# A change to a kernel

A Trainium2 kernel in raw Bass. Each change is traced through the code before it is run; then its result is given, and at the end why.

## The inputs

From the reference program:

~~~python
D_MODEL = 1024
BATCH = 1
SEQ = 512
DEPTH = 2
D_MIX = D_MODEL
N_DIRS = 2
DN_HEADS = 4
DN_DK = 128
DN_DV = 128
DN_KEY = DN_HEADS * DN_DK
DN_VAL = DN_HEADS * DN_DV
DN_CONV = 5
DN_CHUNK = 64
HY_WIDTH = D_MIX - DN_VAL
HY_ORDER = 2
HY_SHORT = 3
HY_EMB = 33
HY_FILTER_HIDDEN = 64
HY_DIRS = 2
HY_FAST_DECAY_PCT = 0.3
HY_SLOW_DECAY_PCT = 1.5
HY_DECAY_TARGET = 1e-2
D_FF = 2816
RMS_EPS = 1e-6
_O_Q = DN_KEY
_O_K = 2 * DN_KEY
_O_V = _O_K + DN_VAL
_O_Z = _O_V + DN_VAL
_O_B = _O_Z + N_DIRS * DN_HEADS
_O_A = _O_B + N_DIRS * DN_HEADS
D_IN = _O_A + 3 * HY_WIDTH
IN_SPLITS = (_O_Q, _O_K, _O_V, _O_Z, _O_B, _O_A)
N_MIXERS = 2
N_ATTN_LAYERS = (DEPTH + 1) // 2
N_POOL_LAYERS = DEPTH // 2
GRID_W = 64
EPS = 1e-6
HEAD_DIM = 64
N_HEADS = D_MODEL // HEAD_DIM
N_KV_HEADS = 4
GQA_GROUP = N_HEADS // N_KV_HEADS
Q_BLOCK = 128
ROPE_THETA = 10000.0
ROPE_PAIRS = HEAD_DIM // 4
QKV_DIM = (N_HEADS + 2 * N_KV_HEADS) * HEAD_DIM
POOL_WINDOWS = (2, 4, 8, 16)
MEM_LEN = 256
def setup_inputs(seed=0):
    out = dict(first_inputs(seed))
    for name, value in second_inputs(seed + 1).items():
        if name != "x":
            out[name + "_2"] = value
    return out
def setup_inputs(seed=0):
    import zlib
    import numpy as np
    out = dict(_drawn_inputs(seed))
    spreads = {}
    factors = {'ffn1_norm': 2.858,
     'dn_norm': 4.247,
     'hy_f_freq': 7.313,
     'hy_norm': 2.939,
     'ffn2_norm': 4.752,
     'attn_norm_2': 5.619,
     'attn_q_gain_2': 8.0,
     'attn_k_gain_2': 8.0,
     'xattn_norm_2': 7.494,
     'mem_norm_2': 5.213,
     'ffn_conv_b_2': 8.218,
     'pool_norm_2': 2.741,
     'pool_scale_2': 2.694,
     'ffn_norm_2': 3.156}
    for name, (base, spread) in spreads.items():
        noise = np.random.default_rng([zlib.crc32(name.encode()), seed]).standard_normal(out[name].shape)
        drawn = base * np.exp(spread * noise) if base else spread * noise
        out[name] = __import__('jax').numpy.asarray(drawn.astype(out[name].dtype))
    for name, factor in factors.items():
        out[name] = (out[name] * factor).astype(out[name].dtype)
    return out
~~~

## The kernel

This version passes the check below. Parts that the changes do not touch are left out, as marked.

~~~python
import math
from contextlib import ExitStack, contextmanager
import numpy as np
import concourse.bass as bass
from concourse import mybir
F32 = mybir.dt.float32
F32R = mybir.dt.float32r
ACT = mybir.ActivationFunctionType
ALU = mybir.AluOpType
AXIS = mybir.AxisListType
P = 128
T = 512
D = 1024
DEPTH = 2
KD = D // P
# ... lines 16 to 18 left out
HEADS = 4
DIRS = 2
DN_CONV = 5
HY = 512
HYT = HY // P
ORDERS = 2
# ... lines 25 to 28 left out
A_HEADS, A_KV, A_DIM = 16, 4, 64
# ... lines 30 to 32 left out
POOL_WINDOWS = (2, 4, 8, 16)
# ... lines 34 to 43 left out
C2_CONV = 40
N_COLS2 = C2_CONV + NF * 2 * 4
# ... lines 46 to 61 stand in the diff
            self.made[what] = self.sems.enter_context(self.nc.semaphore(f"{self.name}_{what}"))
# ... lines 63 to 88 stand in the diff
    def sem(self, what):
        return self.stage.sem(self.prefix + what)
class Steps:
    def __init__(self, eng, sem):
        self.eng, self.sem, self.count, self.base = eng, sem, 0, 0
    def then_wait(self, ins):
        ins.then_inc(self.sem, 1)
        self.count += 1
        self.eng.wait_ge(self.sem, self.base + self.count)
    @contextmanager
    def loop(self, i, turns, per_turn):
        before, self.base, self.count = self.base + self.count, self.base + self.count + i * per_turn, 0
# ... lines 101 to 109 left out
def product3(nc, out, w_hi, w_lo, x_hi, x_lo, start, stop, on=False):
    nc.tensor.matmul(out, w_hi, x_hi, start=start, stop=False, skip_group_check=on)
# ... lines 112 to 119 stand in the diff
    def __init__(self, nc, ctx, m, name, src, first, slots=(0, 1), kind=None, ahead=AHEAD):
        self.nc, self.m, self.src, self.first, self.slots, self.kind = nc, m, src, first, slots, kind
        self.ahead = ahead
        self.loaded = [ctx.enter_context(nc.semaphore(f"{name}_early{slot}")) for slot in range(2)]
        self.more = [ctx.enter_context(nc.semaphore(f"{name}_more{slot}")) for slot in range(2)] \
            if kind == "heads" else None
    def load(self, sp, S, turns=None):
        for slot in self.slots:
# ... lines 128 to 130 left out
    def load_more(self, sp, S):
        for slot in range(2):
            sp.wait_ge(S.sem("next_split"), slot + 1)
            sp.dma_start(self.m.w_raw[:, slot, :], self.src[self.first + 2 + slot]).then_inc(self.more[slot], 16)
    def split_act(self, act, S, used=None, slot=0):
# ... lines 136 to 140 left out
    def split_dve(self, dve, S, slot=0):
        dve.wait_ge(S.sem("next_hi"), slot + 1)
        self.nc.vector.tensor_tensor(self.m.w_lo[:, slot, :], self.m.w_raw[:, slot, :],
                                     self.m.w_hi[:, slot, :].bitcast(F32), ALU.subtract)\
            .then_inc(S.sem("next_split"), 1)
    def second_act(self, act, S, used=None):
        if self.kind in ("pairs", "rows"):
            self.split_act(act, S, used, 1)
    def second_dve(self, dve, S):
        if self.kind in ("pairs", "rows"):
            self.split_dve(dve, S, 1)
    def products(self, pe, S, mean=None):
# ... lines 153 to 193 stand in the diff
        for slot in range(2):
            S.made[f"w_early{slot}"] = early.loaded[slot]
            if early.more is not None:
                S.made[f"w_loaded{slot}"] = early.more[slot]
    def loads(self, sp, S, src, first, turns, base, width=UNIT):
# ... lines 199 to 203 left out
    def begin_act(self, act, nc, S):
        act.sem_inc(S.sem("w_hi0"), 1)
        if self.early.kind is not None:
            act.sem_inc(S.sem("w_hi1"), 1)
            return
        act.wait_ge(self.early.loaded[1], 16)
        nc.scalar.activation(self.hi[:, 1, :], self.raw[:, 1, :], ACT.Copy).then_inc(S.sem("w_hi1"), 1)
    def begin_dve(self, dve, nc, S):
        dve.sem_inc(S.sem("w_split0"), 1)
        if self.early.kind is not None:
            dve.sem_inc(S.sem("w_split1"), 1)
        else:
            self.split_dve(dve, nc, S, 1, 0)
    def split_act(self, act, nc, S, slot, turn, width=UNIT):
# ... lines 218 to 220 left out
    def split_dve(self, dve, nc, S, slot, turn, width=UNIT):
# ... lines 222 to 229 left out
    last = nc.vector.tensor_tensor(m.ssq[:, :], m.ssq[:, :], m.sq[:, :], ALU.add)
# ... lines 231 to 234 left out
def mean_square(nc, m):
    return nc.tensor.matmul(m.bank[7][:, :], m.mean[:, :], m.ssq[:, :], start=True, stop=True)
def root_act(act, nc, m, S):
    nc.scalar.activation(m.root[:, :], m.bank[7][:, :], ACT.Sqrt, bias=m.eps[:, 0:1]).then_inc(S.sem("rms"), 1)
def inverse_dve(dve, nc, m, S, steps, clear=True):
    dve.wait_ge(S.sem("rms"), 1)
    refine_rsqrt(nc, steps, m.rb[:, :], m.root[:, :], m.bank[7][:, :], m.sq[:, :])
    if clear:
        steps.then_wait(nc.vector.memset(m.ssq[:, :], 0.0))
# ... lines 244 to 249 left out
def hidden_act(act, nc, m, S, d, gain):
    act.wait_ge(S.sem("x_new"), d + 1)
    nc.scalar.activation(m.h_hi[:, d, :], m.x[:, d, :], ACT.Copy, scale=gain(d)).then_inc(S.sem("next_h_hi"), 1)
def hidden_dve(dve, nc, m, S, d, gain):
    dve.wait_ge(S.sem("next_h_hi"), d + 1)
    nc.vector.scalar_tensor_tensor(m.h_lo[:, d, :], m.x[:, d, :], gain(d), m.h_hi[:, d, :].bitcast(F32),
                                   op0=ALU.mult, op1=ALU.subtract).then_inc(S.sem("next_h"), 1)
def residual_dve(dve, nc, m, S, steps, d, psum, scale, gain, free=None):
# ... lines 258 to 260 left out
    if free is not None:
        dve.sem_inc(free, 1)
# ... lines 263 to 268 left out
def pair_pe(pe, nc, m, S, ring, i, base, x_tiles, first=None, free="pair_free", after=None, bank=0, slots=(0, 1)):
    for slot in slots:
        if first is None:
            pe.wait_ge(S.sem(f"w_split{slot}"), i + base + 1)
            pe.wait_ge(S.sem(f"{free}{slot}"), i + base + 1)
        begun = first == "out" or (first == "heads" and slot == 0)
        left = range(KD // 2) if first == "out" else range(HEADS_AHEAD, KD) if begun else range(KD)
        for j, k in [(j, k) for k in range(ring.early.ahead, KD) for j in range(2)] if first == "pairs" and slot == 0 else \
                [(j, k) for j in range(2) for k in left]:
            w_hi, w_lo = ring.tile(slot, j * KD + k)
            last = product3(nc, m.bank[bank + 2 * slot + j][:, :], w_hi, w_lo, *x_tiles(k),
                            start=(k == 0 and not begun), stop=(k == left[-1]))
            if k == left[-1]:
# ... lines 282 to 284 left out
def free_banks(dve, S, free="pair_free"):
    for slot in range(2):
# ... lines 287 to 293 stand in the diff
            if early.more is None:
# ... lines 295 to 297 left out
        def _(pe):
            if renorm is not None:
                mean_square(nc, m).then_inc(S.sem("mean_square"), 1)
# ... lines 301 to 305 left out
        def _(act):
            ring.begin_act(act, nc, S)
            if renorm is not None:
                act.wait_ge(S.sem("mean_square"), 1)
# ... lines 310 to 345 left out
def gated_ffn(nc, m, early, name, w_pair, pair_first, w_down, down_first, scale, own_gain, gain, then, inner=None):
# ... lines 347 to 349 left out
    begun = PLAIN // 2
# ... lines 351 to 357 stand in the diff
        a_hi = S.sb("act_hi", [P, NF, T], F32R)
# ... lines 359 to 396 left out
        def _(pe):
# ... lines 398 to 400 left out
            def summed(n):
# ... lines 402 to 408 left out
            def seven(s, k):
# ... lines 410 to 416 left out
                product(c, *part(t1), summed(0)).then_inc(done, 1)
                pe.wait_ge(S.sem(f"w_split{s}"), k + begun + 1)
                pe.wait_ge(copied, 4 * k + 1)
                product(a, t24_hi[s][:, 0, :], t24_lo[s][:, 0, :], summed(1), start=False).then_inc(done, 1)
# ... lines 421 to 434 left out
            def down(d, b, i, split=False):
                pe.wait_ge(S.sem(f"down_free{b}"), i + 1)
                for slot in range(2):
                    pe.wait_ge(S.sem(f"w_split{slot}"), d + turns + 1)
                    for k in range(half):
# ... lines 440 to 442 left out
                        w_hi, w_lo = ring.tile(slot, k)
# ... lines 444 to 557 left out
        def _(dve):
# ... lines 559 to 723 left out
            steps.then_wait(nc.vector.memset(m.ssq[:, :], 0.0))
# ... lines 725 to 748 left out
def conv_ffn(nc, m, early, name, w_pair, pair_first, w_down, down_first, scale, own_gain, gain, then, conv_column, band_src):
# ... lines 750 to 752 left out
    begun = CONV_PLAIN // 2
# ... lines 754 to 760 stand in the diff
        a_hi = S.sb("act_hi", [P, NF, T], F32R)
# ... lines 762 to 765 left out
        conv_s = m.normed
# ... lines 767 to 804 left out
        def _(pe):
# ... lines 806 to 808 left out
            def summed(n):
# ... lines 810 to 842 left out
            def down(d, b, i, split=False):
                pe.wait_ge(S.sem(f"down_free{b}"), i + 1)
                for slot in range(2):
                    pe.wait_ge(S.sem(f"w_split{slot}"), d + turns + 1)
                    for k in range(half):
# ... lines 848 to 850 left out
                        w_hi, w_lo = ring.tile(slot, k)
# ... lines 852 to 994 left out
        def _(dve):
# ... lines 996 to 1008 left out
            def taps(slot, i, j):
# ... lines 1010 to 1188 left out
def o_region(nc, ctx, m, name):
    m.o_at = (nc.sbuf_base + 31) // 32 * 32
    assert m.o_at % GRID == 0, m.o_at
    m.o_hi = ctx.enter_context(nc.sbuf_tensor(f"{name}_o_hi", [P, KD, T], F32R))
    m.o_lo = ctx.enter_context(nc.sbuf_tensor(f"{name}_o_lo", [P, KD, T], F32R))
class Places:
    def __init__(self, nc, m, name):
        self.nc, self.name, self.at, self.end = nc, name, m.o_at, m.o_at + 2 * KD * T * 4
# ... lines 1197 to 1204 left out
def token_squares_pe(nc, m, ssq, at):
    for t in range(TT):
        last = nc.tensor.matmul(m.bank[7][:, at + t:at + t + 1], ssq[:, t * P:(t + 1) * P], m.inv_d[:, 0:1],
                                start=True, stop=True)
    return last
# ... lines 1210 to 1214 left out
def rows_pe(pe, nc, m, S, ring, turn, banks, x_tile, tiles, waits=None, ahead=0):
    for slot in range(2):
        pe.wait_ge(S.sem(f"w_split{slot}"), turn + 1)
        for t, k4 in [(t, k4) for k4 in range(4) for t in range(tiles)] if slot == 0 else \
# ... lines 1219 to 1226 left out
            w_lo = ring.lo[:, slot, k4 * T:(k4 + 1) * T]
# ... lines 1228 to 1230 left out
            if k4 == 3:
                last.then_inc(S.sem(f"rows{slot}"), 1)
def attention(nc, m, io, early, gain, out_early, then):
# ... lines 1234 to 1245 left out
    def moved_then(i):
        j = PAIRS - 1 if i == A_HEADS + 2 else (i - 5) // 2
# ... lines 1248 to 1254 stand in the diff
            k_s = S.sb("k_s", [P, A_KV, T], F32R)
# ... lines 1256 to 1305 left out
            def _(pe):
                def rows(c, t, slot, first=0, end=4):
                    bank = row_bank(c, t)
                    for k4 in range(first, end):
                        k = 4 * slot + k4
                        tokens, w = slice(t * P, (t + 1) * P), slice(k4 * T, (k4 + 1) * T)
                        last = product3(nc, bank[:, :], m.h_hi[:, k, tokens], m.h_lo[:, k, tokens], ring.hi[:, slot, w],
                                        ring.lo[:, slot, w], start=(k == 0), stop=(k == KD - 1))
                    if end == 4:
                        last.then_inc(S.sem(f"rows{slot}"), 1)
# ... lines 1316 to 1369 left out
                        pe.wait_ge(S.sem("summed"), u - 1)
# ... lines 1371 to 1394 left out
                        pe.wait_ge(S.sem("o_lo"), pair - 1)
# ... lines 1396 to 1422 left out
            def _(act):
                def row_square(n):
# ... lines 1425 to 1430 left out
                    if c == 0:
                        values = row_bank(c, t)[:, 256:512].rearrange("p (k d) -> p k d", k=A_KV)
# ... lines 1433 to 1490 left out
                def summed(h, t):
# ... lines 1492 to 1494 left out
                    nc.scalar.activation(bank[:, :], bank[:, :], ACT.Exp, bias=least[:, u:u + 1], scale=-1.0, accum_out=total[:, u:u + 1]).then_inc(S.sem("summed"), 1)
                def made(h, st):
# ... lines 1497 to 1530 left out
                        act.wait_ge(S.sem("summed"), TT * i + TT)
# ... lines 1532 to 1584 left out
            def _(dve):
# ... lines 1586 to 1682 left out
                for i in range(LAST):
# ... lines 1684 to 1698 left out
                    if (j := moved_then(i)) is not None:
                        dve.wait_ge(S.sem("weighed"), 2 * TT * (j + 1))
                        nc.vector.tensor_copy(m.o_hi[:, j, :], m.bank[6 + j % 2][:, :]).then_inc(S.sem("o_hi"), 1)
                        dve.wait_ge(S.sem("o_hi"), j + 1)
                        nc.vector.tensor_tensor(m.o_lo[:, j, :], m.bank[6 + j % 2][:, :], m.o_hi[:, j, :].bitcast(F32),
                                                ALU.subtract).then_inc(S.sem("o_lo"), 1)
# ... lines 1705 to 1716 left out
def cross_attention(nc, m, io, i, early, gain, out_early, then):
    scale = float(X_DIM) ** -0.5
    mem_gain = column2(m, i, C2_MEM)
    H_T = lambda k: (m.h_hi[:, k, :], m.h_lo[:, k, :])
    with ExitStack() as ctx:
        def sb(name, shape, dtype=F32):
            return ctx.enter_context(nc.sbuf_tensor(f"x{i}_{name}", shape, dtype))
        o_region(nc, ctx, m, f"x{i}")
        q_at = (nc.sbuf_base + 31) // 32 * 32
        q_t = sb("q_t", [P, KD, T])
# ... lines 1727 to 1733 stand in the diff
            mem_hi = place("mem_hi", [P, KD, MEM], F32R)
            lo_at = place.at
# ... lines 1736 to 1762 left out
            def _(pe):
# ... lines 1764 to 1770 stand in the diff
                                        start=(k == 0), stop=(k == KD - 1))
                        if k == KD - 1:
                            last.then_inc(S.sem(f"tiles{slot}"), 1)
                tiles(0, 0, T, H_T, first=True)
                tiles(0, 1, T, H_T)
                if i == 0:
                    pe.wait_ge(S.sem("mem_squares"), 1)
                    token_squares_pe(nc, m, mssq, 0).then_inc(mnorm.sem("mean_square"), 1)
# ... lines 1779 to 1816 left out
                def values(h):
                    pe.wait_ge(S.sem("turned_lo"), 2 * h + 2)
                    for c in range(2):
                        if h == 1:
                            pe.wait_ge(S.sem("o_lo"), c + 1)
                        elif h == 2:
                            pe.wait_ge(S.sem("exp_done"), TT * (h + 1))
                        elif h == 3:
                            pe.wait_ge(S.sem("o_lo"), 2 + c + 1)
                        for st in range(MT):
                            d = slice(h * X_DIM + c * P, h * X_DIM + (c + 1) * P)
                            last = product3(nc, value_bank(h, c)[:, :], v_hi[:, st, d], v_lo[:, st, d],
                                            prob_t[:, h % 2, st, :], prob_t_lo[:, h, st, :],
                                            start=(st == 0), stop=(st == MT - 1))
                        last.then_inc(S.sem("o_done"), 1)
# ... lines 1832 to 1846 left out
                values(1)
                values(2)
                turn_weights(3)
                for j in range(2):
# ... lines 1851 to 1859 stand in the diff
                    for j in range(2):
                        act.wait_ge(S.sem(f"tiles{slot}"), 2 * (turn - 2) + j + 1)
# ... lines 1862 to 1879 left out
                def outputs(h):
                    for c in range(2):
                        act.wait_ge(S.sem("o_done"), 2 * h + c + 1)
                        nc.scalar.activation(m.o_hi[:, 2 * h + c, :], value_bank(h, c)[:, :], ACT.Copy)\
                            .then_inc(S.sem("o_hi"), 1)
                def split_next(turn, slot):
                    act.wait_ge(S.sem(f"tiles{slot}"), 2 * turn + 2)
# ... lines 1887 to 1894 left out
                if i == 0:
                    act.wait_ge(mnorm.sem("mean_square"), 1)
                    token_root_act(act, nc, m, mnorm)
                split_next(1, 0)
                for k in range(KD):
                    act.wait_ge(mnorm.sem("normed"), k + 1)
                    nc.scalar.activation(mem_hi[:, k, :], m.normed[:, k % 2, 0:MEM], ACT.Copy)\
                        .then_inc(mnorm.sem("h_hi"), 1)
                split_next(1, 1)
                for c in range(2):
                    for slot in range(2):
                        act.wait_ge(S.sem(f"rows{slot}"), MT * (c + 1))
# ... lines 1907 to 1916 left out
                out_early.split_act(act, S, (S.sem("tiles0"), 8))
                move_keys(5, 1)
                turned_out(0)
                out_early.split_act(act, S, (S.sem("tiles1"), 8), 1)
# ... lines 1921 to 1931 left out
            def _(dve):
# ... lines 1933 to 1960 left out
                    dve.wait_ge(mnorm.sem("h_hi"), k + 1)
# ... lines 1962 to 1968 left out
                        .then_inc(mnorm.sem("normed"), 1)
# ... lines 1970 to 2005 left out
                def rests(h):
                    for c in range(2):
                        dve.wait_ge(S.sem("o_hi"), 2 * h + c + 1)
                        nc.vector.tensor_tensor(m.o_lo[:, 2 * h + c, :], value_bank(h, c)[:, :],
                                                m.o_hi[:, 2 * h + c, :].bitcast(F32), ALU.subtract)\
                            .then_inc(S.sem("o_lo"), 1)
# ... lines 2012 to 2044 left out
def pool_map_pe(nc, m, g):
    for t in range(TT):
        out = mapped_tile(m, g, t)
        tokens = slice(t * P, (t + 1) * P)
        for c in range(2):
            w = slice((2 * g + c) * 2 * P, (2 * g + c + 1) * 2 * P)
            last = product3(nc, out, m.h_hi[:, 2 * g + c, tokens], m.h_lo[:, 2 * g + c, tokens],
                            m.w_hi[:, 0, w], m.w_lo[:, 0, w], start=(c == 0), stop=(c == 1))
# ... lines 2053 to 2059 stand in the diff
        rows = S.sb("rows", [P, len(POOL_WINDOWS), TT, 2 * P])
        groups = len(POOL_WINDOWS)
# ... lines 2062 to 2066 left out
        def _(pe):
# ... lines 2068 to 2071 left out
            def windowed(g):
                pe.wait_ge(S.sem("scaled"), TT * (g + 1))
                for j in range(2):
# ... lines 2075 to 2079 left out
                    for a, b, blocks in pool_segments():
                        for t in blocks:
                            at = a - (t * P - REACH)
                            last = nc.tensor.matmul(m.bank[WINDOWED[d % 3]][:, a:b], rows[:, g, t, j * P:(j + 1) * P],
                                                    band[:, g, t, at:at + b - a], start=(t == blocks[0]),
                                                    stop=(t == blocks[-1]))
                    last.then_inc(S.sem("windowed"), 1)
# ... lines 2087 to 2094 stand in the diff
            for g in range(groups):
# ... lines 2096 to 2102 left out
        def _(act):
            token_root_act(act, nc, m, S)
            act.wait_ge(S.sem("inverted"), 1)
            def scaled(g):
                act.wait_ge(S.sem("mapped"), g + 1)
                for t in range(TT):
                    nc.scalar.activation(rows[:, g, t, :], mapped_tile(m, g, t), ACT.Copy, scale=m.rinv[:, t:t + 1]).then_inc(S.sem("scaled"), 1)
            def finish(d):
                act.wait_ge(S.sem("mapped"), min(groups, d // 2 + 1))
                hidden_act(act, nc, m, S, d, gain)
                if d >= 2:
                    act.wait_ge(S.sem("summed"), d - 1)
                nc.scalar.activation(m.normed[:, d % 2, :], m.x[:, d, :], ACT.Square).then_inc(S.sem("squared"), 1)
# ... lines 2116 to 2126 left out
        def _(dve):
# ... lines 2128 to 2130 left out
            dve.sem_inc(S.sem("inverted"), 1)
            steps.then_wait(nc.vector.memset(m.ssq[:, :], 0.0))
# ... lines 2133 to 2141 left out
            then.second_dve(dve, S)
SINES = (16, 20, 24)
# ... lines 2144 to 2150 stand in the diff
        ba = place("ba", [P, KD * 16])
        ba_parts = place("ba_parts", [P, KD, 32], F32R)
# ... lines 2153 to 2158 left out
        values = gate_values(nc, m, S, gates, L)
# ... lines 2160 to 2181 left out
        def _(pe):
# ... lines 2183 to 2201 left out
            for k in range(KD):
                h_hi, h_lo = h_tile(k)
# ... lines 2204 to 2226 left out
            for n in range(4):
                pe.wait_ge(S.sem("folded_value"), n // 2 + 1)
                for c in range(HYT):
                    last = nc.tensor.transpose(m.bank[4 + n][:, c * P:(c + 1) * P],
# ... lines 2231 to 2237 stand in the diff
            ring.begin_act(act, nc, S)
# ... lines 2239 to 2400 left out
        for to, beta in ((gates.beta_r, gates.beta), (gates.beta_r2, gates.beta_r)):
# ... lines 2402 to 2471 left out
def delta_places(nc, m, L):
    def tile(ap):
        return ap.rearrange("p (h n) -> p h n", h=HEADS)
    made = {("state", 0): tile(m.normed[:, 0, :]), ("state", 1): tile(m.normed[:, 1, :]), ("y", 0): tile(m.sq[:, :]),
# ... lines 2476 to 2483 left out
    free = [m.w_raw_at + i * T * 4 for i in range(2 * UNIT // T)]
# ... lines 2485 to 2490 left out
def first_turn(nc, m, gates, made, qkv_t):
# ... lines 2492 to 2494 left out
        b.ahead, b.chunk = m.bank[6 + l], (0, TT - 1)[l]
# ... lines 2496 to 2523 left out
    def pe_keys(pe, S):
        for l, b in enumerate(lanes):
# ... lines 2526 to 2542 stand in the diff
            return S.sb(name, shape), at
        table = S.sb("dft", [P, DFT_COLS])
        spec, spec_at = placed("spec", [P, ORDERS, 2, TT, HY])
# ... lines 2546 to 2558 left out
        rows = over("rows", [P, ORDERS, TT, HY], m.hy_at, HYT * T * 4)
# ... lines 2560 to 2581 left out
        def _(pe):
# ... lines 2583 to 2593 left out
            def taps(n):
# ... lines 2595 to 2601 left out
                last.then_inc(S.sem("taps"), 1)
# ... lines 2603 to 2636 left out
            pe.sem_inc(S.sem("taps"), 1)
# ... lines 2638 to 2669 left out
                    pe.wait_ge(S.sem("spectrum_out"), 8)
                forward(1, f)
# ... lines 2672 to 2678 stand in the diff
                if i == 0:
                    act.wait_ge(S.sem("turned_back"), 1)
                act.wait_ge(S.sem("rows_turned"), max(4, i + 1))
                nc.scalar.activation(rows[:, n // TT - 1, n % TT, :], turned_bank(i)[:, :], ACT.Copy)\
# ... lines 2683 to 2704 left out
        def _(dve):
            steps = Steps(dve, S.sem("dve_steps"))
            def combine(n):
                o, t = n // TT, n % TT
                dve.wait_ge(S.sem("taps"), n + 1)
# ... lines 2710 to 2779 left out
            turn0.dve_steps(dve, S)
            gated(1, 0)
            turn0.dve_gaps(dve, S)
# ... lines 2783 to 2789 stand in the diff
        junk = nc.alloc_sbuf_tensor_at(f"delta{L}_junk", [P, T], F32, offset=m.o_at + HYT * T * 4)
# ... lines 2791 to 2815 left out
        def sem(what, l):
            return S.sem(f"{what}{l}")
        def piece_bank(b, which, n):
            return b.ahead if n or which is None else b.bank[which]
        def kept(what, l, n):
            if n < TT // 2:
                return sem(what + "_kept", l), n + KEPT[0].count(what + "_kept"), made[what + "_kept", n, l][:, :, :]
# ... lines 2823 to 2835 left out
        mean, rms, rinv, rtmp = (t[:, 0:2 * HEADS].rearrange("p (c h) -> p c h", h=HEADS)
# ... lines 2837 to 2856 left out
        def _(pe):
# ... lines 2858 to 2929 left out
                last.then_inc(S.sem("mean_square"), 1)
# ... lines 2931 to 2948 left out
            for n in range(TT):
# ... lines 2950 to 3027 left out
                for l, b in enumerate(lanes):
# ... lines 3029 to 3035 left out
                    for h in range(HEADS):
# ... lines 3037 to 3039 left out
                        last = nc.tensor.matmul(o, b.v_new[:, h, :], b.attn[n % 2][:, h, :], start=(n == 0), stop=True)
# ... lines 3041 to 3044 left out
                        last.then_inc(sem("o_done", l), 1)
# ... lines 3046 to 3052 stand in the diff
        @S.block.scalar
        def _(act):
            def wait(what, l, n):
                if made_by(what, n):
                    act.wait_ge(sem(what, l), made_by(what, n))
# ... lines 3058 to 3094 left out
            def keep(what, n, done, bank):
                for l, b in enumerate(lanes if n < TT // 2 else ()):
                    if done is not None:
                        act.wait_ge(sem(done, l), made_by(done, n))
                    move(made[what, n, l], bank(b)).then_inc(sem(what, l), 1)
# ... lines 3100 to 3134 left out
                nc.scalar.activation(m.o_hi[:, 0:HEADS, t], z_t[:, :, t], ACT.Copy).then_inc(sem("o_hi", l), 1)
# ... lines 3136 to 3211 left out
                        .then_inc(sem("attn", l), 1)
# ... lines 3213 to 3282 left out
                dve.wait_ge(S.sem("mean_square"), n - TT + 3)
# ... lines 3284 to 3304 left out
                dve.wait_ge(sem("o_hi", l), n - TT + 3)
# ... lines 3306 to 3371 left out
def persistent(nc, ctx):
    m = Group()
    def sb(name, shape, dtype=F32):
        return ctx.enter_context(nc.sbuf_tensor(name, shape, dtype))
# ... lines 3376 to 3388 left out
    m.normed = sb("normed", [P, 2, T])
    m.ssq = sb("ssq", [P, T])
# ... lines 3391 to 3396 left out
    m.mean = sb("mean", [P, P])
# ... lines 3398 to 3410 left out
    m.w_lo = top("w_lo", [P, 2, UNIT], F32R)
    m.w_lo_at = at
    m.w_hi = top("w_hi", [P, 2, UNIT], F32R)
    m.h_lo = top("hidden_lo", [P, KD, T], F32R)
    m.h_hi = top("hidden_hi", [P, KD, T], F32R)
    m.arena_end = at
    m.added, m.added_count = ctx.enter_context(nc.semaphore("conv_added")), 0
    m.band_loaded = ctx.enter_context(nc.semaphore("band_loaded"))
    m.bank = [ctx.enter_context(nc.psum_tensor(f"bank{b}", [P, T], F32)) for b in range(8)]
# ... lines 3420 to 3424 left out
    return lambda k: m.cols[:, at + k:at + k + 1]
# ... lines 3426 to 3432 stand in the diff
            v = ap.rearrange("p (j k) -> p j k", j=2)
            return [v[:, :, h * T:(h + 1) * T] for h in range(2)]
        raw, hi, lo = (halves(w[:, 0, :]) for w in (m.w_raw, m.w_hi, m.w_lo))
# ... lines 3436 to 3460 left out
        def _(pool):
            steps = Steps(pool, S.sem("pool_steps"))
            nc.gpsimd.memset(m.eps[:, :], EPS).then_inc(S.sem("eps_made"), 1)
            nc.gpsimd.memset(m.mean[:, :], 1.0 / D).then_inc(S.sem("mean_made"), 1)
# ... lines 3465 to 3476 left out
        def _(act):
            act.wait_ge(S.sem("eps_made"), 1)
            nc.scalar.activation(m.rtmp[:, 0:1], m.eps[:, :], ACT.Sqrt)
            def tile(k):
                if k % 2 == 0:
                    act.wait_ge(S.sem(f"x_loaded{k // 2}"), 16)
                nc.scalar.activation(m.h_hi[:, k, :], m.x[:, k, :], ACT.Copy, scale=gain(k)).then_inc(S.sem("next_h_hi"), 1)
# ... lines 3484 to 3501 left out
        def _(dve):
            steps = Steps(dve, S.sem("dve_steps"))
            nc.vector.memset(m.ssq[:, :], 0.0).then_inc(S.sem("zeros"), 1)
# ... lines 3505 to 3510 left out
            weights_rest(0).then_inc(S.sem("next_split"), 1)
# ... lines 3512 to 3521 left out
            steps.then_wait(nc.vector.tensor_tensor(m.ssq[:, :], m.ssq[:, :], m.sq[:, :], ALU.add))
            dve.wait_ge(S.sem("four_added"), 1)
            nc.vector.tensor_tensor(m.ssq[:, :], m.ssq[:, :], pairs[:, 2, :], ALU.add).then_inc(S.sem("squares"), 1)
            then.second_dve(dve, S)
            dve.wait_ge(S.sem("consts"), 48)
            first = DEPTH * N_COLS + C2_MIX
# ... lines 3528 to 3534 stand in the diff
            for k in [*range(own - 2), own, own - 2, own - 1, *range(own + 1, KD)]:
# ... lines 3536 to 3569 left out
def mixer(nc, m, io, L, early, gain, out_early, then):
    with ExitStack() as ctx:
        def sb(name, shape):
            return ctx.enter_context(nc.sbuf_tensor(f"mix{L}_" + name, shape, F32))
# ... lines 3574 to 3577 left out
        gates.sum, gates.last, gates.to_end = sb("sum", [P, TT, 8]), sb("last", [P, TT, 8]), sb("to_end", [P, TT, 8])
# ... lines 3579 to 3581 left out
        gates.mean, gates.hy = sb("mean", [P, 2 * HEADS]), sb("hy", [P, 4, TT])
# ... lines 3583 to 3585 left out
        with ExitStack() as inner:
# ... lines 3587 to 3590 left out
            made = delta_places(nc, m, L)
            taps = (nc.alloc_sbuf_tensor_at(f"mix{L}_taps_w", [P, 2, ORDERS * HY], F32, offset=m.w_raw_at),
                    nc.alloc_sbuf_tensor_at(f"mix{L}_fade", [P, TT, HY], F32, offset=m.w_raw_at + UNIT * 4))
            mixer_in(nc, m, early, io, L, qkv_t, z_t, hy_t, fold, m.sq, gates, taps)
            hy_rows = hyena(nc, m, io, L, hy_t, fold, m.sq, taps, first_turn(nc, m, gates, made, qkv_t))
        delta_rule(nc, m, L, z_t, qkv_t, hy_rows, gates, made, out_early)
        out_stage(nc, m, out_early, f"mixout{L}", io["w_out"], L * (KD // 2), gain, then)
DFT_COLS = 6 * TT * T // 2
# ... lines 3599 to 3604 stand in the diff
        begin(nc, m, io, column(m, 0, C_FFN1), ffn1)
        for L in range(DEPTH):
            mix_in, mix_out = early(f"mixin{L}", "w_in", L * 14, kind="pairs"), early(f"mixout{L}", "w_out", L * (KD // 2), kind="out")
            ffn2 = early(f"ffn2_{L}", "w_gu2", L * NF, kind="pairs")
            gated_ffn(nc, m, ffn1, f"ffn1_{L}", io["w_gu1"], L * NF, io["w_down1"], L * 2 * KD, 0.5,
                      column(m, L, C_FFN1), column(m, L, C_MIX), mix_in)
            mixer(nc, m, io, L, mix_in, column(m, L, C_FFN2), mix_out, ffn2)
            if L + 1 < DEPTH:
                ffn1 = early(f"ffn1_{L + 1}", "w_gu1", (L + 1) * NF, kind="pairs")
                gated_ffn(nc, m, ffn2, f"ffn2_{L}", io["w_gu2"], L * NF, io["w_down2"], L * 2 * KD, 0.5,
                          column(m, L, C_FFN2), column(m, L + 1, C_FFN1), ffn1)
            else:
                qkv = early("qkv", "w_qkv", 0, kind="rows")
                gated_ffn(nc, m, ffn2, f"ffn2_{L}", io["w_gu2"], L * NF, io["w_down2"], L * 2 * KD, 0.5,
                          column(m, L, C_FFN2), twice_gain(m), qkv, inner=lambda d: m.final[:, d:d + 1])
        def conv_column(i):
            base = DEPTH * N_COLS + i * N_COLS2 + C2_CONV
            return lambda f, j: lambda tap: m.cols[:, bass.ds(base + (f * 2 + j) * 4 + tap, 1)]
        mix = qkv
        for i in range(DEPTH):
            proj = early(f"xproj{i}", "w_xattn", 12 * i, kind="pairs")
            if i % 2 == 0:
                attention(nc, m, io, mix, column2(m, i, C2_X), early("attn_out", "w_attn_o", 0, kind="split"), proj)
            else:
                pool_mixer(nc, m, io, i, mix, column2(m, i, C2_X), proj)
            ffnc = early(f"ffnc{i}", "w_gu3", i * NF, kind="pairs")
            cross_attention(nc, m, io, i, proj, column2(m, i, C2_FFN), early(f"xout{i}", "w_xattn_o", 4 * i, kind="heads"), ffnc)
            more = i + 1 < DEPTH
            mix = early("pool", "w_pool", 0, slots=(0,), kind="pool") if more else None
            conv_ffn(nc, m, ffnc, f"ffnc{i}", io["w_gu3"], i * NF, io["w_down3"], i * 2 * KD, 1.0,
                     column2(m, i, C2_FFN), column2(m, i + 1, C2_MIX) if more else None, mix, conv_column(i), io["c_band"])
        final_norm(nc, m, "norm2", 1, out)
# ... lines 3637 to 3656 left out
def _constants():
# ... lines 3658 to 3694 left out
    for g, w in enumerate(POOL_WINDOWS):
        lo, hi = np.clip(n - w // 2, 0, T), np.clip(n + w - w // 2, 0, T)
        whole = ((n[:, None] >= lo) & (n[:, None] < hi)) / (hi - lo) - np.eye(T)
# ... lines 3698 to 3760 left out
~~~

## The check

Each version is built for the chip and then run in the instruction-level simulator with its race detector on. The run must end, and the outputs must be finite and agree with the reference within bounds. A version can fail by a data race, a semaphore race, a deadlock, NaN or inf, wrong values, a read of memory that it has not written, or a refusal by the build. The simulator fills memory that was never written with NaN and refuses most reads of bytes that still belong to an earlier tile.

## Change 1, to the kernel above

~~~diff
--- before.py
+++ after.py
@@ -46,16 +46,20 @@
 class Group:
     pass
 GRID = 512
+class Run:
+    def __init__(self, nc, block, left):
+        self.nc, self.block, self.left = nc, block, left
+        self.expected, self.ended = 0, []
 class Stage:
-    ended = []
-    def __init__(self, nc, name, settle=False):
-        self.nc, self.name, self.settle = nc, name, settle
+    def __init__(self, nc, name, run, settle=False):
+        self.nc, self.name, self.run, self.settle = nc, name, run, settle
         self.made = {}
         self.ctx, self.sems = ExitStack(), ExitStack()
-        self.block = nc.Block(no_gpsimd_drain=True)
+        self.block = self
+        self.arrived = False
     def __enter__(self):
         self.ctx.__enter__()
-        self.block.__enter__()
+        self.before = self.run.expected
         return self
     def sem(self, what):
         if what not in self.made:
@@ -63,26 +67,71 @@
         return self.made[what]
     def sb(self, name, shape, dtype=F32):
         return self.ctx.enter_context(self.nc.sbuf_tensor(f"{self.name}_{name}", shape, dtype))
+    def enter(self, eng):
+        if self.before:
+            eng.wait_ge(self.run.left, self.before)
+    def leave(self, last):
+        last.then_inc(self.run.left, 1)
+        self.arrived = True
+    def clear(self, sp, numbers):
+        first = 0
+        for i in range(1, len(numbers) + 1):
+            if i == len(numbers) or numbers[i] != numbers[i - 1] + 1:
+                sp.sem_clear(range(numbers[first], numbers[i - 1] + 1))
+                first = i
+    def sync(self, program):
+        self.run.expected += 1
+        def whole(sp):
+            self.enter(sp)
+            for sems, numbers in self.run.ended:
+                self.clear(sp, numbers)
+            program(sp)
+            sp.sem_inc(self.run.left, 1)
+        self.run.block.sync(whole)
+    def tensor(self, program):
+        self.run.expected += 1
+        def whole(pe):
+            self.enter(pe)
+            program(pe)
+            if not self.arrived:
+                pe.drain()
+                pe.sem_inc(self.run.left, 1)
+        self.run.block.tensor(whole)
+    def whole(self, program):
+        self.run.expected += 1
+        def whole(eng):
+            self.enter(eng)
+            program(eng)
+            eng.drain()
+            eng.sem_inc(self.run.left, 1)
+        return whole
+    def scalar(self, program):
+        self.run.block.scalar(self.whole(program))
+    def vector(self, program):
+        self.run.block.vector(self.whole(program))
+    def gpsimd(self, program):
+        self.run.expected += 1
+        def whole(pool):
+            self.enter(pool)
+            program(pool)
+            pool.sem_inc(self.run.left, 1)
+        self.run.block.gpsimd(whole)
     def __exit__(self, *exc):
-        self.block.__exit__(*exc)
-        if exc[0] is None:
-            numbers = sorted(s.num for s in self.made.values())
-            first = 0
-            for i in range(1, len(numbers) + 1):
-                if i == len(numbers) or numbers[i] != numbers[i - 1] + 1:
-                    self.nc.sync.sem_clear(range(numbers[first], numbers[i - 1] + 1))
-                    first = i
-        Stage.free()
-        Stage.ended.append(self.sems)
-        if self.settle:
-            self.nc.all_engine_barrier()
-            Stage.free()
+        run = self.run
+        for sems, numbers in run.ended:
+            sems.close()
+        numbers = sorted(s.num for s in self.made.values())
+        run.ended = [] if self.settle else [(self.sems, numbers)]
+        if self.settle and exc[0] is None:
+            all_left = run.expected
+            run.expected += 1
+            def tail(sp):
+                sp.wait_ge(run.left, all_left)
+                self.clear(sp, numbers)
+                sp.sem_inc(run.left, 1)
+            run.block.sync(tail)
+            self.sems.close()
         self.ctx.__exit__(*exc)
-    @staticmethod
-    def free():
-        for sems in Stage.ended:
-            sems.close()
-        Stage.ended.clear()
 class Renamed:
     def __init__(self, stage, prefix):
         self.stage, self.prefix = stage, prefix
@@ -112,8 +161,9 @@
     nc.tensor.matmul(out, w_hi, x_lo, start=False, stop=False, skip_group_check=on)
     return nc.tensor.matmul(out, w_lo, x_hi, start=False, stop=stop, skip_group_check=on)
 UNIT = 2 * KD * P
-AHEAD = 4
-AHEAD_ROWS = 2
+AHEAD = 6
+BEHIND = 2
+AHEAD_ROWS = 3
 OUT_BANK = 2
 HEADS_AHEAD = 6
 class Early:
@@ -153,41 +203,53 @@
         nc, m = self.nc, self.m
         pe.wait_ge(S.sem("next_split"), 1)
         if self.kind == "pairs":
-            for k in range(self.ahead):
+            def tiles(first, end):
+                for k in range(first, end):
+                    for j in range(2):
+                        c = slice((j * KD + k) * P, (j * KD + k + 1) * P)
+                        last = product3(nc, m.bank[j][:, :], m.w_hi[:, 0, c], m.w_lo[:, 0, c], m.h_hi[:, k, :],
+                                        m.h_lo[:, k, :], start=(k == 0), stop=False)
+                return last
+            for k in range(self.ahead - BEHIND):
                 pe.wait_ge(S.sem("next_h"), k + 1)
-                for j in range(2):
-                    c = slice((j * KD + k) * P, (j * KD + k + 1) * P)
-                    product3(nc, m.bank[j][:, :], m.w_hi[:, 0, c], m.w_lo[:, 0, c], m.h_hi[:, k, :], m.h_lo[:, k, :],
-                             start=(k == 0), stop=False)
+                last = tiles(k, k + 1)
+            pe.wait_ge(S.sem("next_h"), self.ahead)
             if mean is None:
                 pe.wait_ge(S.sem("squares"), 1)
-                mean_square(nc, m)
+                last = mean_square(nc, m)
             else:
-                mean()
+                last = mean() or last
+            S.leave(last)
+            tiles(self.ahead - BEHIND, self.ahead)
         elif self.kind == "rows":
-            for k in range(AHEAD_ROWS):
-                pe.wait_ge(S.sem("next_h"), k + 1)
+            def rows(k):
                 for t in range(TT):
                     tokens, c = slice(t * P, (t + 1) * P), slice(k * T, (k + 1) * T)
                     product3(nc, m.bank[t][:, :], m.h_hi[:, k, tokens], m.h_lo[:, k, tokens], m.w_hi[:, 0, c],
                              m.w_lo[:, 0, c], start=(k == 0), stop=False)
+            for k in range(AHEAD_ROWS - 1):
+                pe.wait_ge(S.sem("next_h"), k + 1)
+                rows(k)
+            pe.wait_ge(S.sem("next_h"), AHEAD_ROWS)
             pe.wait_ge(S.sem("squares"), 1)
             pe.wait_ge(S.sem("inner_summed"), KD)
             token_squares_pe(nc, m, m.normed[:, 1, :], TT)
-            token_squares_pe(nc, m, m.ssq, 0)
+            S.leave(token_squares_pe(nc, m, m.ssq, 0))
+            rows(AHEAD_ROWS - 1)
         elif self.kind == "pool":
             for g in range(2):
                 pe.wait_ge(S.sem("next_h"), 2 * g + 2)
                 pool_map_pe(nc, m, g)
             pe.wait_ge(S.sem("squares"), 1)
-            token_squares_pe(nc, m, m.ssq, 0)
+            S.leave(token_squares_pe(nc, m, m.ssq, 0))
     def out_products(self, pe, S, slot, j, tiles=range(KD // 2, KD), start=True):
         nc, m = self.nc, self.m
         pe.wait_ge(S.sem("next_split"), slot + 1)
         for k in tiles:
             c = slice((j * KD + k) * P, (j * KD + k + 1) * P)
-            product3(nc, m.bank[OUT_BANK + 2 * slot + j][:, :], m.w_hi[:, slot, c], m.w_lo[:, slot, c],
-                     m.o_hi[:, k, :], m.o_lo[:, k, :], start=(start and k == tiles[0]), stop=False)
+            last = product3(nc, m.bank[OUT_BANK + 2 * slot + j][:, :], m.w_hi[:, slot, c], m.w_lo[:, slot, c],
+                            m.o_hi[:, k, :], m.o_lo[:, k, :], start=(start and k == tiles[0]), stop=False)
+        return last
 class Ring:
     def __init__(self, S, m, early):
         self.raw, self.hi, self.lo, self.early = m.w_raw, m.w_hi, m.w_lo, early
@@ -287,7 +349,7 @@
         dve.sem_inc(S.sem(f"{free}{slot}"), 1)
 def out_stage(nc, m, early, name, w, first, gain, then, renorm=None):
     turns = KD // 4
-    with Stage(nc, name) as S:
+    with Stage(nc, name, m.run) as S:
         ring = Ring(S, m, early)
         @S.block.sync
         def _(sp):
@@ -351,7 +413,7 @@
     th, kh, quarter = T // 2, KD // 2, KD // 2 * P
     first, later = slice(0, th), slice(th, T)
     P1, M5, U2, U3 = range(4)
-    with Stage(nc, name) as S:
+    with Stage(nc, name, m.run) as S:
         ring = Ring(S, m, early)
         at = (nc.sbuf_base + 31) // 32 * 32
         assert at % GRID == 0
@@ -754,7 +816,7 @@
     th, kh, quarter = T // 2, KD // 2, KD // 2 * P
     first, later = slice(0, th), slice(th, T)
     P1, M5, U2, U3 = range(4)
-    with Stage(nc, name) as S:
+    with Stage(nc, name, m.run) as S:
         ring = Ring(S, m, early)
         at = (nc.sbuf_base + 31) // 32 * 32
         assert at % GRID == 0
@@ -1248,7 +1310,7 @@
         return j if i >= 5 and (i % 2 == 1 or i == A_HEADS + 2) else None
     with ExitStack() as ctx:
         o_region(nc, ctx, m, "a")
-        with Stage(nc, "attn") as S:
+        with Stage(nc, "attn", m.run) as S:
             ring = Ring(S, m, early)
             rot = nc.alloc_sbuf_tensor_at("attn_rot", [P, 2, A_HEADS // 2, TT, 2, A_DIM], F32R, offset=m.o_at)
             q_s = S.sb("q_s", [P, 4, T], F32R)
@@ -1727,7 +1789,7 @@
         prob_t_lo = nc.alloc_sbuf_tensor_at(f"x{i}_prob_t_lo", [P, X_HEADS, MT, T], F32R, offset=q_at)
         k_t = sb("k_t", [P, KD, MEM])
         v_hi, v_lo = sb("v_hi", [P, MT, D], F32R), sb("v_lo", [P, MT, D], F32R)
-        with Stage(nc, f"xproj{i}") as S:
+        with Stage(nc, f"xproj{i}", m.run) as S:
             ring = Ring(S, m, early)
             place = Places(nc, m, f"xproj{i}")
             mem = place("mem", [P, KD, MEM])
@@ -1764,7 +1826,7 @@
                 def tiles(turn, slot, n, x_tiles, first=False):
                     if turn:
                         pe.wait_ge(S.sem(f"w_split{slot}"), turn + 1)
-                    for j, k in [(j, k) for k in range(AHEAD, KD) for j in range(2)] if first else \
+                    for j, k in [(j, k) for k in range(early.ahead, KD) for j in range(2)] if first else \
                             [(j, k) for j in range(2) for k in range(KD)]:
                         w_hi, w_lo = ring.tile(slot, j * KD + k)
                         last = product3(nc, tile_bank(turn, slot, j)[:, 0:n], w_hi, w_lo, *x_tiles(k),
@@ -1851,9 +1913,9 @@
                     pe.wait_ge(S.sem("o_lo"), 4)
                     out_early.out_products(pe, S, 0, j, range(KD // 2))
                 values(3)
-                for j in range(2):
-                    pe.wait_ge(S.sem("o_lo"), 6)
-                    out_early.out_products(pe, S, 0, j, range(KD // 2, HEADS_AHEAD), start=False)
+                pe.wait_ge(S.sem("o_lo"), 6)
+                S.leave(out_early.out_products(pe, S, 0, 0, range(KD // 2, HEADS_AHEAD), start=False))
+                out_early.out_products(pe, S, 0, 1, range(KD // 2, HEADS_AHEAD), start=False)
             @S.block.scalar
             def _(act):
                 def move_keys(turn, slot):
@@ -2053,7 +2115,7 @@
     return last
 def pool_mixer(nc, m, io, i, early, gain, then):
     scale_column = column2(m, i, C2_SCALE)
-    with Stage(nc, "pool") as S:
+    with Stage(nc, "pool", m.run) as S:
         for slot in range(2):
             S.made[f"w_early{slot}"] = early.loaded[slot]
         band = m.band
@@ -2087,8 +2149,11 @@
             def mean_squares(tiles):
                 for d in tiles:
                     pe.wait_ge(S.sem("squared"), d + 1)
-                    nc.tensor.matmul(m.bank[7][:, :], m.mean[:, :], m.normed[:, d % 2, :], start=(d == 0),
-                                     stop=(d == KD - 1)).then_inc(S.sem("summed"), 1)
+                    last = nc.tensor.matmul(m.bank[7][:, :], m.mean[:, :], m.normed[:, d % 2, :], start=(d == 0),
+                                            stop=(d == KD - 1))
+                    if d < KD - 1:
+                        last.then_inc(S.sem("summed"), 1)
+                return last
             pe.sem_inc(S.sem("mapped"), 2)
             mapped(2)
             pe.wait_ge(m.band_loaded, 16)
@@ -2144,7 +2209,7 @@
 def mixer_in(nc, m, early, io, L, qkv_t, z_t, hy_t, fold, hid, gates, taps):
     first = L * 14
     col = lambda at: m.cols[:, L * N_COLS + at:L * N_COLS + at + 1]
-    with Stage(nc, f"mixin{L}") as S:
+    with Stage(nc, f"mixin{L}", m.run) as S:
         ring = Ring(S, m, early)
         place = Places(nc, m, f"mixin{L}")
         mid = place("mid", [P, 4, T])
@@ -2231,7 +2296,7 @@
                                                folded[:, n // 2, c, n % 2 * P:(n % 2 + 1) * P], m.ident[:, :])
                 last.then_inc(S.sem("value_turned"), 1)
             pe.wait_ge(S.sem("w_ready"), 1)
-            first_tap(nc, m, hid, taps[0])
+            S.leave(first_tap(nc, m, hid, taps[0]))
         @S.block.scalar
         def _(act):
             values.act = act
@@ -2526,17 +2591,19 @@
             pe.wait_ge(S.sem("gaps"), l + 1)
             for h in range(HEADS):
                 k = qkv_t[:, HEADS + h, b.chunk * P:(b.chunk + 1) * P]
-                nc.tensor.matmul(b.ahead[:, h * P:(h + 1) * P], k, k, start=True, stop=True)
+                last = nc.tensor.matmul(b.ahead[:, h * P:(h + 1) * P], k, k, start=True, stop=True)
+        return last
     v.dve_steps, v.dve_gaps, v.pe_spread, v.pe_keys, v.act_grown = dve_steps, dve_gaps, pe_spread, pe_keys, act_grown
     return v
 def tap_bank(m, n, i):
     return m.bank[i if n == 0 else 6 - 2 * (n % 2) + i]
 def first_tap(nc, m, hid, w):
     for i in range(2):
-        nc.tensor.matmul(tap_bank(m, 0, i)[:, :], hid[:, 0:P], w[:, i, 0:HY], start=True, stop=True)
+        last = nc.tensor.matmul(tap_bank(m, 0, i)[:, :], hid[:, 0:P], w[:, i, 0:HY], start=True, stop=True)
+    return last
 TURNED = (4, 5, 8, 9, 6, 7, 10, 11)
 def hyena(nc, m, io, L, hy_t, fold, hid, taps_from, turn0):
-    with Stage(nc, f"hyena{L}", settle=True) as S:
+    with Stage(nc, f"hyena{L}", m.run, settle=True) as S:
         half = T // 2
         def placed(name, shape):
             at = (nc.sbuf_base + 31) // 32 * 32
@@ -2672,7 +2739,7 @@
             backward(1, 0)
             turn0.pe_spread(pe, S)
             backward(1, 1)
-            turn0.pe_keys(pe, S)
+            S.leave(turn0.pe_keys(pe, S))
         @S.block.scalar
         def _(act):
             for i, n in enumerate(TURNED):
@@ -2783,7 +2850,7 @@
             gated(1, 1)
     return z
 def delta_rule(nc, m, L, z_t, qkv_t, hy_rows, gates, made, then):
-    with Stage(nc, f"delta{L}", settle=True) as S:
+    with Stage(nc, f"delta{L}", m.run, settle=True) as S:
         def over(name, at):
             return nc.alloc_sbuf_tensor_at(f"delta{L}_" + name, [P, HEADS, T], F32, offset=m.o_at + at)
         sqs, both = over("sqs", 0), over("both", KD * T * 4)
@@ -3046,7 +3113,7 @@
             then.out_products(pe, S, 0, 0)
             mean_squares(LAST)
             then.out_products(pe, S, 0, 1)
-            then.out_products(pe, S, 1, 0)
+            S.leave(then.out_products(pe, S, 1, 0))
             for l in range(DIRS):
                 inverse_spread(LAST, l)
             then.out_products(pe, S, 1, 1)
@@ -3426,7 +3493,7 @@
 def twice_gain(m):
     return lambda k: m.twice[:, k:k + 1]
 def begin(nc, m, io, gain, then):
-    with Stage(nc, "begin") as S:
+    with Stage(nc, "begin", m.run) as S:
         squares = S.sb("squares", [P, KD, T])
         pairs = S.sb("square_pairs", [P, KD // 2, T])
         def halves(ap):
@@ -3528,7 +3595,7 @@
             nc.vector.tensor_tensor(m.twice[:, :], m.final[:, 0:KD], m.cols[:, first:first + KD], ALU.mult)
 BESIDE = 2
 def final_norm(nc, m, name, which, out):
-    with Stage(nc, name, settle=True) as S:
+    with Stage(nc, name, m.run, settle=True) as S:
         @S.block.sync
         def _(sp):
             own = KD - BESIDE
@@ -3599,6 +3666,8 @@
 def program(nc, io, out):
     with ExitStack() as ctx:
         m = persistent(nc, ctx)
+        left = ctx.enter_context(nc.semaphore("left"))
+        m.run = Run(nc, ctx.enter_context(nc.Block(no_gpsimd_drain=True)), left)
         def early(name, w, first, slots=(0, 1), kind=None, ahead=AHEAD):
             return Early(nc, ctx, m, name, io[w], first, slots, kind, ahead)
         ffn1 = early("ffn1_0", "w_gu1", 0, kind="pairs", ahead=KD - 1)
~~~

### Trace

Step 1. The hunks in order.
- `Run`/`Stage`: one Block for the whole program. The counter `left` and `expected` replace the per-stage block end. Clears move into the next stage's sync program, or into `tail` where `settle` is set.
- `AHEAD` 4 to 6, `BEHIND` 2, `AHEAD_ROWS` 2 to 3.
- `Early.products`: the last tiles (w_hi slot 0, h_hi, banks 0 and 1, or banks 0 to 3 for rows) move behind `S.leave`. `out_products` returns its last matmul.
- `out_stage`, both ffns, attn, xproj, pool, mixin, hyena, delta, begin and final_norm pass `m.run`.
- xproj: the first range starts at `early.ahead`. The final `o_lo` wait leaves the loop, and `S.leave` sits between two `out_products` calls.
- pool: the d = 7 matmul no longer increments `summed`.
- mixin and hyena: `S.leave` on the last printed matmul. delta: `S.leave` before `inverse_spread` and `out_products(1, 1)`.
- `program`: makes `left` and `m.run`.

Step 2. The counter. A stage with sync, tensor, scalar and vector adds 4 to `expected`, and gpsimd adds a fifth. Each engine contributes one increment: `sp.sem_inc`, the matmul of `leave` or drain plus `sem_inc`, drain plus `sem_inc` for ACT and DVE, and the pool's. First stage: `before` is 0, so no wait. If begin has five programs, the second stage waits for 5. The middle and last stages follow the same sum. With `settle`, `all_left = run.expected` and `tail` adds one, so the next stage waits past the clear. The arithmetic agrees. `left` is never cleared, and nothing shared between engines needs a finer value.

Step 3. Do semaphore numbers come back before they are cleared? Stage N puts its numbers in `run.ended`. The sync program of N+1 clears them after `enter`. `sems.close()` runs at N+1's exit, so N+2 is the first that can take those numbers, and it waits for all of N+1. The numbers of a settled stage are cleared by `tail` before the next stage's `enter` passes. Engines that have left entirely are safe. That leaves whatever PE does after its early `leave`.

Step 4. `products`, kind "pairs", ahead = 6. Tiles k = 0..3 run after `next_h` ≥ k+1. Then `pe.wait_ge(S.sem("next_h"), self.ahead)` asks for 6, then `squares`, then the mean matmul with `leave`, then `tiles(4, 6)`. The inner `tiles` holds only `product3`, so no wait follows the leave. For begin, ahead = 7: 0..4 before, 5 and 6 after. The starting wait `next_split` ≥ 1 also stands before. TensorE matmuls complete in program order, so the leave covers all earlier tiles and the mean.

Step 5. Are the late tiles a data race with the next stage? They read w_hi/w_lo slot 0 and h tiles 4 and 5, and write banks 0 and 1. The next stage's printed `root_act` and `inverse_dve` touch bank 7, root, rb, sq and ssq. `begin_act` in its unconditional part only increments. Matmuls that follow on PE are in order, so a refill of slot 0 gated on a PE completion also covers the late tiles. The refill gates of `split_act` in `Ring` are left out. No printed write overlaps.

Step 6. Does a consumer skip k = 4, 5? `pair_pe` starts at `ring.early.ahead`, and xproj now does too with `first=True`: k = 6, 7, continuing with start false since k is never 0. The ffns' first parts and attention's use of the row constant are left out.

Step 7. Rows: rows(0) and rows(1), waits for `next_h` ≥ 3, `squares` and `inner_summed`, two token squares, leave, rows(2). No wait stands after the leave; banks 0 to 3 are not bank 7. Closed by the helper `rows`, which contains only `product3`.

Step 8. Pool. `summed` now reaches 7 rather than 8. ACT's largest printed wait is `d - 1` = 6 at d = 7. The d = 7 matmul carries the `left` increment as the returned `last`. `mean() or last` takes it if the hidden lambda returns it; that lambda is not printed.

Step 9. mixin and hyena. `first_tap` has no wait and is the last printed PE action. `pe_keys` waits `gaps` ≥ l+1 before each lane's matmuls, and its last matmul (lane 1, head 3) leaves, so both waits precede the leave.

Step 10. xproj's end. `pe.wait_ge(S.sem("o_lo"), 6)` is taken once, before the leave. `out_products(pe, S, 0, 0, range(4, 6))` returns its last matmul, and `then_inc(self.run.left, 1)` goes on it. Next comes `out_products(pe, S, 0, 1, range(4, 6))`. Its body begins with `pe.wait_ge(S.sem("next_split"), slot + 1)`, a wait for `next_split` ≥ 1 on a semaphore of the xproj stage. Can the clear overtake it? `next_split` is in `S.made`, so it is in `numbers`. The out stage's sync waits `left` ≥ before, then `self.clear(sp, numbers)`. Once ACT, DVE and sync have left, PE's own increment from the j = 0 matmul completes that count. Nothing PE does after that matmul is awaited.

Step 11. Could the earlier wait on the same value protect it? PE saw `next_split` ≥ 1 in earlier calls, but this is a new wait instruction. If sync clears first, the value is 0 and nothing raises it again, so PE would stay there. If the sequencer takes the wait while the matmul is in flight, the value is still there. The semaphore increment fires on completion and the wait comes later in program order, so neither outcome is guaranteed: the clear is unordered with a wait.

Step 12. delta is the same with larger scope. `S.leave(then.out_products(pe, S, 1, 0))` stands before two `inverse_spread(LAST, l)` calls and `out_products(pe, S, 1, 1)`, whose first line waits `next_split` ≥ 2. Do ACT or DVE hold back the clear? They may wait for `inverse_spread`, whose body is left out, and leave after it. Even so, the wait in `out_products(1, 1)` comes after both spreads, and no printed increment follows it before `tail`. `tail` waits only `all_left`, then clears. mixout can also receive the freed number, since `self.sems.close()` runs at once. delta0 runs before the first xproj, so this instance is met first.

Step 13. Data side of the late out products: they read o_hi, o_lo and w slots, and write bank `OUT_BANK + 2*slot + j`, that is 5 for (1, 1) and 3 for (0, 1). The out stage's later matmuls on those banks follow in PE order, and its evacuations wait on them. No data fault is visible in the printed lines.

Step 14. Weighing. The counter, the number reuse and the moved tiles hold in the printed lines. The two `next_split` waits behind a `leave` do not: the clear in `tail`, or in the next sync program, has no order with them. A hang needs the unlucky timing, whereas a race detector needs only the missing order. The forecast is therefore a semaphore race, first in delta0. The remaining doubt is whether the check counts a wait already met earlier on the same engine.

Verdict before the run: it fails with a semaphore race (chance of passing: 24 in 100).

### Result

The version failed with a semaphore race.

~~~text
SemaphoreRace: SP (I-5698) clears semaphore 196:delta0_next_split from 2 to 0 and is not ordered after PE (I-4880)'s wait for it >= 2, which this update can make false again: on hardware the wait may pass before that, after it, or never.
~~~

## Trying a fix

Step 12 found it: SP (I-5698) is `tail` clearing 196:delta0_next_split from 2 to 0; PE (I-4880) is the >= 2 wait in `out_products(1, 1)`, behind `leave`. Step 10 names xproj's twin. Both repeat a wait already taken, so dropping them there keeps the early leave.

~~~diff
--- before.py
+++ after.py
@@ -243,7 +243,8 @@
             pe.wait_ge(S.sem("squares"), 1)
             S.leave(token_squares_pe(nc, m, m.ssq, 0))
-    def out_products(self, pe, S, slot, j, tiles=range(KD // 2, KD), start=True):
+    def out_products(self, pe, S, slot, j, tiles=range(KD // 2, KD), start=True, waited=False):
         nc, m = self.nc, self.m
-        pe.wait_ge(S.sem("next_split"), slot + 1)
+        if not waited:
+            pe.wait_ge(S.sem("next_split"), slot + 1)
         for k in tiles:
             c = slice((j * KD + k) * P, (j * KD + k + 1) * P)
@@ -1916,5 +1917,5 @@
                 pe.wait_ge(S.sem("o_lo"), 6)
                 S.leave(out_early.out_products(pe, S, 0, 0, range(KD // 2, HEADS_AHEAD), start=False))
-                out_early.out_products(pe, S, 0, 1, range(KD // 2, HEADS_AHEAD), start=False)
+                out_early.out_products(pe, S, 0, 1, range(KD // 2, HEADS_AHEAD), start=False, waited=True)
             @S.block.scalar
             def _(act):
@@ -3117,5 +3118,5 @@
             for l in range(DIRS):
                 inverse_spread(LAST, l)
-            then.out_products(pe, S, 1, 1)
+            then.out_products(pe, S, 1, 1, waited=True)
         @S.block.scalar
         def _(act):
~~~

In delta, `out_products(1, 0)` waits for 2 before the leave; in xproj, earlier slot 0 calls wait for 1. The late matmuls therefore keep their data order and carry no wait for a clear to overtake. No count or space changes. The main risk is hidden: `inverse_spread` still runs behind delta's leave, and any wait in it is safe only if ACT or DVE follows it before leaving. That is likely, so passing is favoured. Chance of passing: 77 in 100.

The patched version passed the check.

The run confirms that no wait which the check faults is left; the patched version was not run on a chip. The patch cures the fault: both late calls hold only matmuls, and both early leaves stay, so it gives up no overlap. The xproj hunk was not tested alone. The forecast's "safe only if ACT or DVE follows it" is too narrow: `tail` also waits for SP's increment. That forecast guesses at `inverse_spread`, which is left out.

## Why change 1 failed

A clear must be ordered after every wait that it can make false; the rule comes from the message. In the starting kernel the same waits stood before the stage's `block.__exit__`, and the clears came after that. The message also says that a chip may pass the wait before the clear, after it, or never; a late PE could hang. No chip run shows this.

The trace in hindsight. The forecast before the run was right. Step 12 decided it, with step 10 for the place in xproj. The result settles the doubt of step 14: the checker does count a wait whose value the same engine had already met. Step 12 left the body of `inverse_spread` open, step 5 the refill gates and step 8 the lambda behind `mean()`; all rest on left-out lines, and the patched version passed with them as they are. The instance in xproj was not reported by the run that stopped at delta0; the patched version removes that wait too.

To carry over. When a stage-end barrier becomes a counter raised before an engine's last work, list every wait that engine still executes after its increment, including those inside helpers and those already satisfied once, and check each against the clear that the counter releases.
